# A change to a kernel

A Trainium2 kernel in Tile. Each change is traced through the code before it is run; then its result is given, and at the end why.

## The inputs

From the reference program:

~~~python
D_MODEL = 1024
BATCH = 1
SEQ = 1024
DEPTH = 1
HGRN_EXPAND = 128
HGRN_WIDTH = D_MODEL
HGRN_HEADS = HGRN_WIDTH // HGRN_EXPAND
HGRN_HEAD_V = HGRN_WIDTH // HGRN_HEADS
HGRN_CHUNK = 16
POOL_WINDOWS = (2, 4, 8, 16)
POOL_GROUPS = len(POOL_WINDOWS)
POOL_WIDTH = D_MODEL
POOL_GROUP_DIM = POOL_WIDTH // POOL_GROUPS
D_FF = 4 * D_MODEL
IN_COLS = 4 * HGRN_WIDTH + POOL_WIDTH + 2 * D_MODEL
DEEPNORM_ALPHA = (2.0 * DEPTH) ** 0.25
DEEPNORM_BETA = (8.0 * DEPTH) ** -0.25
LN_EPS = 1e-5
RMS_EPS = 1e-6
kernel_name = "hgrn2_multiscale_pool_gated_hybrid_deepnorm"
_drawn_inputs = setup_inputs
def setup_inputs(seed: int = 0) -> dict:
    key = jax.random.key(seed)
    ks = jax.random.split(key, 15)
    f32 = jnp.float32
    nrm = lambda k, s: jax.random.normal(k, s, f32)
    return {
        "x": nrm(ks[0], (BATCH, SEQ, D_MODEL)),
        "w_in": nrm(ks[1], (DEPTH, D_MODEL, IN_COLS)) * D_MODEL ** -0.5,
        "lb_logits": nrm(ks[2], (DEPTH + 1, HGRN_WIDTH)) * 0.5,
        "hgrn_norm_g": 1.0 + 0.05 * nrm(ks[3], (DEPTH, HGRN_WIDTH)),
        "w_a": nrm(ks[4], (DEPTH, HGRN_WIDTH, D_MODEL)) * HGRN_WIDTH ** -0.5,
        "w_pool": nrm(ks[5], (DEPTH, POOL_GROUPS, POOL_GROUP_DIM, POOL_GROUP_DIM)) * POOL_GROUP_DIM ** -0.5,
        "pool_scale": 1.0 + 0.05 * nrm(ks[6], (DEPTH, POOL_WIDTH)),
        "w_out": nrm(ks[7], (DEPTH, D_MODEL, D_MODEL)) * (D_MODEL ** -0.5) * DEEPNORM_BETA,
        "ln1_g": 1.0 + 0.05 * nrm(ks[8], (DEPTH, D_MODEL)),
        "ln1_b": 0.02 * nrm(ks[9], (DEPTH, D_MODEL)),
        "w_up": nrm(ks[10], (DEPTH, D_MODEL, D_FF)) * D_MODEL ** -0.5,
        "w_down": nrm(ks[11], (DEPTH, D_FF, D_MODEL)) * (D_FF ** -0.5) * DEEPNORM_BETA,
        "ln2_g": 1.0 + 0.05 * nrm(ks[12], (DEPTH, D_MODEL)),
        "ln2_b": 0.02 * nrm(ks[13], (DEPTH, D_MODEL)),
    }
def setup_inputs(seed=0):
    import zlib
    import numpy as np
    out = dict(_drawn_inputs(seed))
    spreads = {}
    factors = {'lb_logits': 6.24, 'hgrn_norm_g': 8.0, 'pool_scale': 4.593, 'ln1_b': 2.727, 'ln2_b': 2.755}
    for name, (base, spread) in spreads.items():
        noise = np.random.default_rng([zlib.crc32(name.encode()), seed]).standard_normal(out[name].shape)
        drawn = base * np.exp(spread * noise) if base else spread * noise
        out[name] = __import__('jax').numpy.asarray(drawn.astype(out[name].dtype))
    for name, factor in factors.items():
        out[name] = (out[name] * factor).astype(out[name].dtype)
    return out
~~~

## The kernel

This version passes the check below.

~~~python
import math
from contextlib import ExitStack, nullcontext
import concourse.bass as bass
import concourse.tile as tile
from concourse import mybir
from concourse.masks import make_identity
from concourse._compat import with_exitstack
F32 = mybir.dt.float32
F32R = mybir.dt.float32r
U32 = mybir.dt.uint32
AF = mybir.ActivationFunctionType
ALU = mybir.AluOpType
_TC = dict(schedule_with_timeline_sim=True)
P = 128
S = 1024
D = 1024
FF = 4096
KT = D // P
HEADS = 8
HALF = 512
CH = HALF // P
SUB = 16
NB = HALF // SUB
HALO = 16
LINE = 16
NW = 10
PRIO_LAST = 3000
QUARTER = HALF // 2
PRIO = 60
WINDOWS = (2, 4, 8, 16)
ALPHA = 2.0 ** 0.25
LN_EPS = 1e-5
RMS_EPS = 1e-6
QSCALE = float(P) ** -0.5
PSUM = bass.MemoryType.PSUM
@with_exitstack
def tile_hybrid_block(
    ctx: ExitStack,
    tc: tile.TileContext,
    x: bass.AP,
    w_in: bass.AP,
    lb_logits: bass.AP,
    hgrn_norm_g: bass.AP,
    w_a: bass.AP,
    w_pool: bass.AP,
    pool_scale: bass.AP,
    w_out: bass.AP,
    ln1_g: bass.AP,
    ln1_b: bass.AP,
    w_up: bass.AP,
    w_down: bass.AP,
    ln2_g: bass.AP,
    ln2_b: bass.AP,
    out: bass.AP,
):
    nc = tc.nc
    V, A, G, PE = nc.vector, nc.scalar, nc.gpsimd, nc.tensor
    x2, out2 = x[0], out[0]
    w_in, w_a, w_out, w_up, w_down, w_pool = (
        t[0] for t in (w_in, w_a, w_out, w_up, w_down, w_pool)
    )
    const = ctx.enter_context(tc.tile_pool(name="const", bufs=1))
    pp = ctx.enter_context(tc.tile_pool(name="pp", bufs=4, space=PSUM))
    hd = ctx.enter_context(tc.tile_pool(name="hd", bufs=1, space=bass.MemoryType.DRAM))
    stat = ctx.enter_context(tc.tile_pool(name="stat", bufs=1))
    pad = ctx.enter_context(tc.tile_pool(name="pad", bufs=1, side="right"))
    G.memset(pad.tile([P, 24], F32, name="pad_top"), 0.0)
    rows_scope, w_scope = ExitStack(), ExitStack()
    act = ctx.enter_context(tc.tile_pool(name="act", bufs=28))
    seq = [0]
    def nm(s):
        seq[0] += 1
        return f"{s}_{seq[0]}"
    def act_tile():
        return act.tile([P, 2, HALF], F32R, tag="act", name=nm("act"))
    def ps_tile(tag="pj", bufs=4):
        return pp.tile([P, HALF], F32, tag=tag, name=nm("ps_" + tag), bufs=bufs)
    def f(t):
        return t.bitcast(F32)
    def mm3(ps, terms):
        n = len(terms)
        for i, (wh, wl, xh, xl) in enumerate(terms):
            PE.matmul(ps, wh, xh, start=i == 0, stop=False)
            PE.matmul(ps, wh, xl, start=False, stop=False)
            PE.matmul(ps, wl, xh, start=False, stop=i == n - 1)
    def split_act(src):
        t = act_tile()
        hi, lo = t[:, 0], t[:, 1]
        A.copy(hi, src)
        V.tensor_sub(lo, src, f(hi))
        return hi, lo
    def split(src, tile_of):
        hi, lo = tile_of(), tile_of()
        A.copy(hi, src)
        V.tensor_sub(lo, src, f(hi))
        return hi, lo
    def split_into(t, src):
        A.copy(t[:, 0], src)
        V.tensor_sub(t[:, 1], src, f(t[:, 0]))
    ident = const.tile([P, P], F32, name="ident")
    make_identity(nc, ident)
    cmask = const.tile([P, P], F32, name="cmask")
    G.memset(cmask, 1.0)
    G.affine_select(
        out=cmask, in_=cmask, compare_op=ALU.is_ge, fill=0.0, base=0,
        pattern=[[1, P]], channel_multiplier=-1,
    )
    eps_rms = const.tile([P, 1], F32, name="eps_rms")
    G.memset(eps_rms, RMS_EPS)
    eps_ln = const.tile([P, 1], F32, name="eps_ln")
    G.memset(eps_ln, LN_EPS)
    inv_n = const.tile([P, HALO], F32, name="inv_n")
    for i in range(HALO):
        G.memset(inv_n[:, i : i + 1], 1.0 / (i + 1))
    r = [None] * 8
    xp = {name: [None] * CH for name in ("a11", "a12", "a22", "s1", "s2", "s3", "s4")}
    def transposed_parts(tiles, off, name, kp, tag):
        ps = ps_tile(tag, 2)
        for c in range(CH):
            PE.transpose(ps[:, c * P : (c + 1) * P], tiles[c][:, off + kp * P : off + (kp + 1) * P], ident)
        xp[name][kp] = act_tile()
        split_into(xp[name][kp], ps)
    def row_sums(t):
        a11, a12 = r[t - CH][:, :HALF], r[t - CH][:, HALF:]
        a21, a22 = r[t][:, :HALF], r[t][:, HALF:]
        s1 = s1_rows[t - CH]
        V.tensor_add(s1, a21, a22)
        V.tensor_sub(a21, a11, a21)
        V.tensor_sub(a11, s1, a11)
        V.tensor_sub(a12, a12, a11)
    def first_tokens(*names):
        for name in names:
            for kp in range(CH):
                transposed_parts(r[:CH], HALF if name == "a12" else 0, name, kp, "tr")
    def second_tokens(name, *tags):
        where = dict(s2=(r[:CH], 0), s3=(r[CH:], 0), s1=(s1_rows, 0), a22=(r[CH:], HALF), s4=(r[:CH], HALF))
        tiles, off = where[name]
        for kp in range(CH):
            transposed_parts(tiles, off, name, kp, tags[kp % len(tags)])
    def prod(ps, w, name, first):
        wh, wl = w
        for k in range(CH):
            th, tl = xp[name][k][:, 0], xp[name][k][:, 1]
            PE.matmul(ps, wh[:, k], th, start=first and k == 0, stop=False, skip_group_check=True)
            PE.matmul(ps, wh[:, k], tl, start=False, stop=False, skip_group_check=True)
            PE.matmul(ps, wl[:, k], th, start=False, stop=k == CH - 1, skip_group_check=True)
    def raw_tile():
        return wq.tile([P, CH, 2, P], F32, tag="raw", name=nm("raw"), bufs=2)
    def w_blocks(src, c1, c2, tile_of=raw_tile):
        raw = tile_of(), tile_of()
        def load(*which):
            for kh in range(2):
                rows_of = src[kh * HALF : (kh + 1) * HALF, :].rearrange("(k p) c -> p k c", p=P)
                if c2 == c1 + P and len(which) == 2:
                    done = nc.sync.dma_start(
                        out=raw[kh].rearrange("p k n c -> p k (n c)"), in_=rows_of[:, :, c1 : c1 + 2 * P]
                    )
                else:
                    for n in which:
                        c = (c1, c2)[n]
                        done = nc.sync.dma_start(out=raw[kh][:, :, n], in_=rows_of[:, :, c : c + P])
            return done
        return raw, load
    def loaded_blocks(*args):
        raw, load = w_blocks(*args)
        load(0, 1)
        return raw
    def w_tile():
        return wq.tile([P, CH, P], F32R, tag="w", name=nm("w"), bufs=NW)
    def w_part(src):
        return split(src, w_tile)
    def w_diff(a, b):
        t = wq.tile([P, CH, P], F32, tag="t", name=nm("t"), bufs=2)
        V.tensor_sub(t, a, b)
        return t
    n_c = [0]
    def c_wide():
        n_c[0] += 1
        pool, n = (wq, 2) if n_c[0] % 3 == 0 else (ca, 4)
        return pool.tile([P, HALF + 2 * HALO], F32, tag="c", name=nm("c"), bufs=n)[:, : HALO + HALF]
    def c_tile():
        return c_wide()[:, HALO:]
    def pair(raw, rooms, takes, pz_tag="pj", twin=False):
        b11, b12, b21, b22 = (raw[kh][:, :, n] for kh in range(2) for n in range(2))
        c, ps = {}, {}
        def copied(room, ps):
            t = room()
            A.copy(t, ps)
            return t
        def added(t, ps):
            V.tensor_add(t, t, ps)
            return t
        def t3():
            c["t"] = w_diff(b22, b12)
            return w_part(c["t"])
        def t2():
            V.tensor_add(c["t"], c["t"], b11)
            return w_part(c["t"])
        def t4():
            V.tensor_sub(c["t"], b21, c["t"])
            return w_part(c["t"])
        def t1():
            return w_part(w_diff(b12, b11))
        def p1(w):
            ps["a"] = ps_tile()
            prod(ps["a"], w, "a11", True)
            c[11] = copied(rooms[0], ps["a"])
        def p2(w):
            ps["c"] = ps_tile()
            prod(ps["c"], w, "a12", True)
        def p7(w):
            ps["z"] = ps_tile(pz_tag, 4 if pz_tag == "pj" else 2)
            prod(ps["z"], w, "s3", True)
            with tc.high_priority(PRIO):
                takes[0](added(c[11], ps["c"]))
                c[22] = copied(rooms[2], ps["z"])
        def p6(w):
            prod(ps["a"], w, "s2", False)
            with tc.high_priority(PRIO):
                c[21] = copied(rooms[1], ps["a"])
        def p4(w):
            prod(ps["z"], w, "a22", False)
            with tc.high_priority(PRIO):
                takes[2](added(c[21], ps["z"]))
        def p5(w):
            prod(ps["a"], w, "s1", False)
            with tc.high_priority(PRIO):
                takes[3](added(c[22], ps["a"]))
        def p3(w):
            prod(ps["a"], w, "s4", False)
            with tc.high_priority(PRIO):
                takes[1](ps["a"])
        def t0():
            return w_part(b11)
        def b_21():
            return w_part(b21)
        def b_22():
            return w_part(b22)
        return (
            ((t0,), ((t0, p1),)),
            ((b_21,), ((b_21, p2),)),
            ((t3, t2), ((t2, p6), (t3, p7))),
            ((t4, t1) if twin else (t1, t4), ((t1, p5), (t4, p4))),
            ((b_22,), ((b_22, p3),)),
        )
    def run(*pairs, made=()):
        for i, steps in enumerate(zip(*pairs)):
            made_now = list(made[i]) if made else []
            if made_now:
                made_now.pop(0)()
            ws = [{operand: operand() for operand in operands} for operands, _ in steps]
            for n in range(len(ws[0])):
                if made_now:
                    made_now.pop(0)()
                for w, (_, products) in zip(ws, steps):
                    operand, product = products[n]
                    product(w[operand])
    def later(*names):
        return [lambda name=name: second_tokens(name, "tr") for name in names]
    MADE = later("s3", "s1"), later("a22", "s4"), ()
    ca = ctx.enter_context(tc.tile_pool(name="ca", bufs=4, reuse_waits="tile"))
    s1_rows = [None] * CH
    wq = w_scope.enter_context(tc.tile_pool(name="wq", bufs=1, side="right", reuse_waits="tile"))
    with tc.tile_pool(name="xr", bufs=8, side="right", reuse_waits="tile") as xr:
        prm_r = xr.tile([32, P], F32, tag="prm", name="prm_r", bufs=1)
        nc.scalar.dma_start(out=prm_r[0:16, :], in_=lb_logits.rearrange("l (j p) -> (l j) p", p=P))
        nc.scalar.dma_start(out=prm_r[16:24, :], in_=hgrn_norm_g[0].rearrange("(j p) -> j p", p=P))
        nc.scalar.dma_start(out=prm_r[24:32, :], in_=pool_scale[0].rearrange("(j p) -> j p", p=P))
        for t in range(8):
            r[t] = xr.tile([P, D], F32, tag="xr", name=nm("xr"))
        s1_rows[:] = [xr.tile([P, HALF], F32, tag="s1", name=nm("s1"), bufs=CH) for _ in range(CH)]
        def load_x(t, i):
            w = slice(i * HALF, (i + 1) * HALF)
            nc.sync.dma_start(out=r[t][:, w], in_=x2[t * P : (t + 1) * P, w])
        blocks = [
            w_blocks(w_in, 0, D),
            w_blocks(w_in, 2 * D, 3 * D, lambda: xr.tile([P, CH, 2, P], F32, tag="raw", name=nm("raw"), bufs=2)),
        ]
        given = [[None] * 4 for _ in range(2)]
        def keep(n, i):
            def take(src):
                given[n][i] = src
            return take
        pairs = [
            pair(raw, (c_tile,) * 3, [keep(n, i) for i in range(4)], "hg", True) for n, (raw, _) in enumerate(blocks)
        ]
        for i in range(2):
            for t in range(CH):
                load_x(t, i)
            blocks[i][1](0)
        for t in range(CH, 8):
            for i in range(2):
                load_x(t, i)
        for _, load in blocks:
            load(1)
        for i, name in enumerate(("a11", "a12")):
            first_tokens(name)
            run(*(p[i : i + 1] for p in pairs))
        prm = const.tile([P, 32], F32, name="prm")
        ps = ps_tile("tr", 2)
        PE.transpose(ps[:, 0:32], prm_r, ident[0:32, 0:32])
        V.tensor_copy(prm, ps[:, 0:32])
        for t in range(CH, 8):
            row_sums(t)
        second_tokens("s2", "tr", "hg")
        run(*(p[2:] for p in pairs), made=MADE)
    g_col, pscale = prm[:, 16:24], prm[:, 24:32]
    lb = const.tile([P, 8], F32, name="lb")
    one_lb = const.tile([P, 8], F32, name="one_lb")
    e01 = const.tile([P, 16], F32, name="e01")
    V.tensor_max(lb, prm[:, 0:8], prm[:, 8:16])
    V.tensor_sub(e01[:, 0:8], prm[:, 0:8], lb)
    V.tensor_sub(e01[:, 8:16], prm[:, 8:16], lb)
    A.activation(e01, e01, AF.Exp)
    V.tensor_add(lb, e01[:, 0:8], e01[:, 8:16])
    V.reciprocal(lb, lb)
    V.tensor_mul(lb, lb, e01[:, 0:8])
    V.tensor_scalar(one_lb, lb, -1.0, 1.0, ALU.mult, ALU.add)
    def dram(name, width=HALF):
        return hd.tile([P, width], F32, tag=name, name=name)
    od = [[dram(f"o{h}_{u}") for u in range(2)] for h in range(HEADS)]
    gad = [[dram(f"ga{j}_{u}") for u in range(2)] for j in range(8)]
    gbd = [[dram(f"gb{j}_{u}") for u in range(2)] for j in range(8)]
    pod = [[dram(f"po{j}_{u}") for u in range(2)] for j in range(8)]
    merged = [[None] * KT for _ in range(2)]
    os = [[None] * KT for _ in range(2)]
    def raw_rows(src, k2, cc):
        raw = raw_tile().rearrange("p k n c -> p (k n c)").rearrange("p (k c) -> p k c", c=HALF)
        rows_of = src[k2 * P : (k2 + 2) * P, cc * HALF : (cc + 1) * HALF].rearrange("(k p) c -> p k c", p=P)
        nc.sync.dma_start(out=raw, in_=rows_of)
        return raw
    def row_tile():
        return w_tile().rearrange("p k c -> p (k c)")
    def loaded(src, tile_of):
        t = tile_of()
        nc.sync.dma_start(out=t, in_=src)
        return t
    def load_o(u, k):
        if os[u][k] is None:
            os[u][k] = split_act(loaded(od[k][u], c_tile))
    def mixed(u, jh):
        banks = [ps_tile() for _ in range(CH)]
        for k2 in range(0, KT, 2):
            raw = raw_rows(w_a, k2, jh)
            for k in (k2, k2 + 1):
                wh, wl = split(raw[:, k - k2], row_tile)
                load_o(u, k)
                o = os[u][k]
                for j in range(CH):
                    w = slice(j * P, (j + 1) * P)
                    for i, (a, b) in enumerate(((wh, o[0]), (wh, o[1]), (wl, o[0]))):
                        PE.matmul(
                            banks[j], a[:, w], b, start=k == 0 and i == 0, stop=k == KT - 1 and i == 2,
                            skip_group_check=True,
                        )
        return banks
    with tc.tile_pool(name="tmp", bufs=1, side="right", reuse_waits="tile") as tmp:
        starts = tmp.tile([P, NB // 2, SUB], F32, name="starts")
        G.memset(starts, 0.0)
        G.memset(starts[:, :, 0:1], 1.0)
        att = [tmp.tile([P, CH, P], F32, name=f"att{i}") for i in range(1)]
        for t in att:
            G.memset(t, 0.0)
        def tt(tag, bufs=1):
            return tmp.tile([P, HALF], F32, tag=tag, name=nm(tag), bufs=bufs)
        def small(tag, shape, bufs=2):
            n = math.prod(shape[1:])
            t = tmp.tile([P, max(n, LINE)], F32, tag=tag, name=nm(tag), bufs=bufs)[:, :n]
            return t if len(shape) == 2 else t.rearrange("p (a b) -> p a b", b=shape[2])
        def head_inputs(h):
            fs, qs, og, vs = ([None, None] for _ in range(4))
            def room(ring, tag):
                ring[1] = tt(tag, 3)
                return ring[1]
            def take_f(u):
                def take(src):
                    t = fs[u] = fs[u] or tt("f", 3)
                    A.activation(t, src, AF.Sigmoid)
                    A.activation(t, t, AF.Identity, bias=lb[:, h : h + 1], scale=one_lb[:, h : h + 1])
                return take
            def take_q(u):
                def take(src):
                    t = qs[u] = tt("q", 3)
                    A.activation(t, src, AF.Sigmoid)
                    V.scalar_tensor_tensor(t, src, QSCALE, t, ALU.mult, ALU.mult)
                return take
            def take_og(u):
                def take(src):
                    t = og[u] = og[u] or tt("og", 3)
                    A.activation(t, src, AF.Sigmoid)
                return take
            def take_v(u):
                def take(src):
                    ps = ps_tile("tr", 2)
                    for c in range(CH):
                        PE.transpose(ps[:, c * P : (c + 1) * P], src[:, c * P : (c + 1) * P], ident)
                    vs[u] = tmp.tile([P, CH, P], F32, tag="v", name=nm("v"), bufs=3)
                    A.copy(vs[u].rearrange("p c d -> p (c d)"), ps)
                return take
            takes = (take_q(0), take_f(0), take_q(1), take_f(1)), (take_v(0), take_og(0), take_v(1), take_og(1))
            if h == 0:
                for ts, srcs in zip(takes, given):
                    for i in (0, 2, 3, 1):
                        ts[i](srcs[i])
            else:
                run(pair(loaded_blocks(w_in, h * P, D + h * P), (c_tile, c_tile, lambda: room(fs, "f")), takes[0]))
                raw = loaded_blocks(w_in, 2 * D + h * P, 3 * D + h * P)
                run(pair(raw, (c_tile, c_tile, lambda: room(og, "og")), takes[1]))
            return fs, qs, og, vs
        def gates(j):
            spare = j == KT - 1
            rooms = [lambda tag=tag: tt(tag, 3) for tag in ("q", "f", "og")] if spare else (c_tile,) * 3
            def take(dst, src=None):
                def put(t):
                    s = (tt("v", 3) if spare else c_tile()) if src else t
                    A.activation(s, t, AF.Sigmoid)
                    nc.sync.dma_start(out=dst, in_=s)
                return put
            run(pair(
                loaded_blocks(w_in, 5 * D + j * P, 6 * D + j * P), rooms,
                (take(gad[j][0]), take(gbd[j][0], True), take(gad[j][1]), take(gbd[j][1])),
            ))
        def pooled(g):
            j, win = 2 * g, WINDOWS[g]
            def mean(c, u):
                for lo in (QUARTER, 0):
                    pv = c[:, lo : lo + HALO + QUARTER]
                    cur = pv
                    for lev in range(g + 1):
                        s = 1 << lev
                        nx = small("pA" if lev % 2 == 0 else "pC", [P, HALO + QUARTER + HALO], 1)[:, : HALO + QUARTER]
                        V.tensor_add(nx[:, 2 * s - 1 :], cur[:, 2 * s - 1 :], cur[:, s - 1 : HALO + QUARTER - s])
                        cur = nx
                    n = HALO
                    if u == 0 and lo == 0:
                        n += win - 1
                        V.tensor_mul(cur[:, HALO:n], cur[:, HALO:n], inv_n[:, : win - 1])
                        V.tensor_sub(pv[:, HALO:n], cur[:, HALO:n], pv[:, HALO:n])
                    V.scalar_tensor_tensor(pv[:, n:], cur[:, n:], 1.0 / win, pv[:, n:], ALU.mult, ALU.subtract)
            def put(c, i, u):
                nc.sync.dma_start(out=pod[j + i][u], in_=c[:, HALO:])
            wide = [[None, None], [None, None]]
            before = small("bef", [P, HALO])
            def room(i, u):
                wide[i][u] = c_wide()
                return wide[i][u][:, HALO:]
            def first(c, i):
                G.memset(c[:, :HALO], 0.0)
                mean(c, 0)
                put(c, i, 0)
            def second(c, i):
                mean(c, 1)
                put(c, i, 1)
            def take_11(_):
                c = wide[0][0]
                A.copy(before, c[:, HALF:])
                first(c, 0)
            def take_21(_):
                c = wide[0][1]
                A.copy(c[:, :HALO], before)
                second(c, 0)
            def take_12(ps):
                c, c22 = c_wide(), wide[1][1]
                A.copy(c[:, HALO:], ps)
                A.copy(c22[:, :HALO], c[:, HALF:])
                first(c, 1)
                second(c22, 1)
            run(pair(
                loaded_blocks(w_in, 4 * D + j * P, 4 * D + (j + 1) * P),
                (lambda: room(0, 0), lambda: room(0, 1), lambda: room(1, 1)), (take_11, take_12, take_21, lambda _: None),
            ))
        def blk(t):
            return t.rearrange("p (b s) -> p b s", s=SUB)
        def pairs_of(t):
            return t.rearrange("p (b e s) -> p b e s", e=2, s=SUB)
        def half64(t, e):
            return t.rearrange("p (c e b s) -> p c e b s", e=2, b=2, s=2 * SUB)[:, :, e]
        def bc(a, shape):
            return a.unsqueeze(len(a.shape)).to_broadcast(shape)
        def hgrn(h, u, ft, q, v, og, state):
            fd = tt("tA")
            for i in range(2):
                w = slice(i * QUARTER, (i + 1) * QUARTER)
                V.tensor_tensor_scan(fd[:, w], starts.rearrange("p b s -> p (b s)"), ft[:, w], 1.0, ALU.max, ALU.mult)
            k = ft
            A.activation(k, ft, AF.Identity, bias=cmask[:, P - 1 : P], scale=-1.0)
            r = tt("tC")
            for i in range(CH):
                w = slice(i * P, (i + 1) * P)
                V.reciprocal(r[:, w], fd[:, w])
            T = small("T", [P, NB])
            G.tensor_copy(T, blk(fd)[:, :, SUB - 1])
            T2 = T.rearrange("p (b e) -> p b e", e=2)
            p32 = small("p32", [P, CH, 4])
            p32f = p32.rearrange("p c b -> p (c b)")
            G.tensor_mul(p32f, T2[:, :, 0], T2[:, :, 1])
            p64 = small("p64", [P, CH, 2])
            p32p = p32f.rearrange("p (b e) -> p b e", e=2)
            G.tensor_mul(p64.rearrange("p c e -> p (c e)"), p32p[:, :, 0], p32p[:, :, 1])
            dec = small("dec", [P, CH])
            G.tensor_mul(dec, p64[:, :, 0], p64[:, :, 1])
            eq = small("eq", [P, CH, 4])
            G.memset(eq[:, :, 0:1], 1.0)
            G.tensor_copy(eq[:, :, 1], p32[:, :, 0])
            G.tensor_copy(eq[:, :, 2], p64[:, :, 0])
            G.tensor_mul(eq[:, :, 3], p64[:, :, 0], p32[:, :, 2])
            ek = small("ek", [P, CH, 4])
            G.memset(ek[:, :, 3:4], 1.0)
            G.tensor_copy(ek[:, :, 2], p32[:, :, 3])
            G.tensor_copy(ek[:, :, 1], p64[:, :, 1])
            G.tensor_mul(ek[:, :, 0], p64[:, :, 1], p32[:, :, 1])
            V.tensor_mul(q, q, fd)
            kc = tt("tD")
            V.tensor_mul(kc, k, r)
            kr = tt("tE")
            V.tensor_mul(blk(kr), blk(kc), bc(T, [P, NB, SUB]))
            A.copy(pairs_of(kc)[:, :, 0], pairs_of(kr)[:, :, 0])
            qc = tt("tF")
            A.copy(pairs_of(qc)[:, :, 1], pairs_of(q)[:, :, 1])
            V.tensor_mul(
                pairs_of(qc)[:, :, 0], pairs_of(q)[:, :, 0],
                bc(pairs_of(r)[:, :, 0, SUB - 1], [P, NB // 2, SUB]),
            )
            V.tensor_mul(pairs_of(q)[:, :, 1], pairs_of(q)[:, :, 1], bc(T2[:, :, 0], [P, NB // 2, SUB]))
            V.tensor_mul(pairs_of(kr)[:, :, 0], pairs_of(kr)[:, :, 0], bc(T2[:, :, 1], [P, NB // 2, SUB]))
            q64 = tmp.tile([P, CH, 2, 32], F32, tag="q64", name=nm("q64"))
            k64 = tmp.tile([P, CH, 2, 32], F32, tag="k64", name=nm("k64"))
            A.copy(q64[:, :, 0], half64(q, 1)[:, :, 0])
            V.tensor_mul(q64[:, :, 1], half64(q, 1)[:, :, 1], bc(p32[:, :, 2], [P, CH, 32]))
            A.copy(k64[:, :, 1], half64(kr, 0)[:, :, 1])
            V.tensor_mul(k64[:, :, 0], half64(kr, 0)[:, :, 0], bc(p32[:, :, 1], [P, CH, 32]))
            qi = tt("tA")
            b32 = lambda t: t.rearrange("p (b s) -> p b s", s=32)
            V.tensor_mul(b32(qi), b32(q), bc(eq.rearrange("p c b -> p (c b)"), [P, 16, 32]))
            ke = tt("tC")
            V.tensor_mul(b32(ke), b32(kr), bc(ek.rearrange("p c b -> p (c b)"), [P, 16, 32]))
            pt = ps_tile("tr", 2)
            for c in range(CH):
                PE.transpose(pt[:, c * P : (c + 1) * P], ke[:, c * P : (c + 1) * P], ident)
            ket = tt("tH")
            A.copy(ket, pt)
            ds = ps_tile("hg", 2)
            for c in range(CH):
                PE.matmul(ds[:, c * P : (c + 1) * P], ket[:, c * P : (c + 1) * P], v[:, c], start=True, stop=True)
            st = tt("st", 2)
            for c in range(CH):
                o = st[:, c * P : (c + 1) * P]
                if state is None and c == 0:
                    V.tensor_copy(o, ds[:, 0:P])
                else:
                    prev = state[:, 3 * P :] if c == 0 else st[:, (c - 1) * P : c * P]
                    V.scalar_tensor_tensor(o, prev, dec[:, c : c + 1], ds[:, c * P : (c + 1) * P], ALU.mult, ALU.add)
            sc = ps_tile("hg", 2)
            for c in range(CH):
                w = slice(c * P, (c + 1) * P)
                PE.matmul(sc[:, w], kc[:, w], qc[:, w], start=True, stop=True)
            for c in range(CH):
                PE.matmul(
                    sc[0:64, c * P + 64 : (c + 1) * P],
                    k64[:, c].rearrange("p a b -> p (a b)"),
                    q64[:, c].rearrange("p a b -> p (a b)"),
                    start=True, stop=True,
                )
            for c in range(CH):
                for b in (0, 2):
                    lo = c * P + b * 32
                    PE.matmul(
                        sc[b * 32 : b * 32 + 32, lo + 32 : lo + 64],
                        kr[:, lo : lo + 32], q[:, lo + 32 : lo + 64], start=True, stop=True,
                    )
            at = att[(2 * h + u) % 1]
            V.copy_predicated(
                at, cmask.bitcast(U32).unsqueeze(1).to_broadcast([P, CH, P]),
                sc.rearrange("p (c t) -> p c t", t=P),
            )
            o = ps_tile("hg", 2)
            for c in range(CH):
                w = slice(c * P, (c + 1) * P)
                first = state is None and c == 0
                PE.matmul(o[:, w], at[:, c], v[:, c], start=True, stop=first)
                if not first:
                    prev = state[:, 3 * P :] if c == 0 else st[:, (c - 1) * P : c * P]
                    PE.matmul(o[:, w], qi[:, w], prev, start=False, stop=True)
            ss = small("ss", [P, CH])
            on = tt("tH")
            for c in range(CH):
                w = slice(c * P, (c + 1) * P)
                A.activation(on[:, w], o[:, w], AF.Square, accum_out=ss[:, c : c + 1])
            A.activation(ss, ss, AF.Sqrt, bias=eps_rms, scale=1.0 / P)
            V.reciprocal(ss, ss)
            for c in range(CH):
                w = slice(c * P, (c + 1) * P)
                A.activation(on[:, w], o[:, w], AF.Copy, scale=ss[:, c : c + 1])
            pt = ps_tile("tr", 2)
            for c in range(CH):
                PE.transpose(pt[:, c * P : (c + 1) * P], on[:, c * P : (c + 1) * P], ident)
            V.scalar_tensor_tensor(og, pt, g_col[:, h : h + 1], og, ALU.mult, ALU.mult)
            if h < HEADS - 1:
                nc.sync.dma_start(out=od[h][u], in_=og)
            else:
                os[u][h] = split_act(og)
            return st
        EXTRAS = {(h, 1): (("pooled", h),) for h in range(4)}
        EXTRAS.update({(h, 1): (("gates", h - 4),) for h in (4, 5)})
        EXTRAS[6, 1] = ("gates", 2), ("gates", 3)
        EXTRAS[7, 0] = tuple(("gates", j) for j in range(4, 8))
        nxt = head_inputs(0)
        for h in range(HEADS):
            fs, qs, og, vs = nxt
            state = None
            for u in range(2):
                with tc.high_priority(PRIO_LAST) if (h, u) == (HEADS - 1, 1) else nullcontext():
                    state = hgrn(h, u, fs[u], qs[u], vs[u], og[u], state)
                if h + 1 < HEADS and u:
                    nxt = head_inputs(h + 1)
                for what, j in EXTRAS.get((h, u), ()):
                    dict(gates=gates, pooled=pooled)[what](j)
                if (h, u) == (HEADS - 1, 0):
                    banks = mixed(0, 0)
    with tc.tile_pool(name="mg", bufs=1, side="right", reuse_waits="tile") as mg:
        def mg_tile(tag, bufs):
            return lambda: mg.tile([P, HALF], F32, tag=tag, name=nm(tag), bufs=bufs)
        wps = [None] * 4
        for u in range(2):
            for jh in range(2):
                if u or jh:
                    banks = mixed(u, jh)
                if (u, jh) == (0, 1):
                    for k in range(KT):
                        load_o(1, k)
                gs = []
                for g in (2 * jh, 2 * jh + 1):
                    if wps[g] is None:
                        raw = mg.tile([P, 2, 2 * P], F32, tag="praw", name=nm("praw"), bufs=1)
                        nc.sync.dma_start(out=raw, in_=w_pool[g].rearrange("(k p) c -> p k c", p=P))
                        wps[g] = split(raw, lambda: mg.tile([P, 2, 2 * P], F32R, tag="wps", name=nm("wps"), bufs=8))
                    pl = [split_act(loaded(pod[2 * g + i][u], c_tile)) for i in range(2)]
                    wh, wl = wps[g]
                    for i in range(2):
                        w = slice(i * P, (i + 1) * P)
                        ps = ps_tile("hg", 2)
                        mm3(ps, [(wh[:, c, w], wl[:, c, w], *pl[c]) for c in range(2)])
                        j = 2 * g + i
                        gs.append(loaded(gbd[j][u], mg_tile("gb", 6)))
                        V.scalar_tensor_tensor(gs[-1], ps, pscale[:, j : j + 1], gs[-1], ALU.mult, ALU.mult)
                for j in range(CH):
                    t = loaded(gad[jh * CH + j][u], mg_tile("ga", 4))
                    V.tensor_mul(t, t, banks[j])
                    V.tensor_add(t, t, gs[j])
                    merged[u][jh * CH + j] = split_act(t)
    rows = rows_scope.enter_context(tc.tile_pool(name="rows", bufs=8, reuse_waits="tile"))
    def stats(t, cc, st):
        V.bn_stats(st[:, cc], t[:, cc * HALF : (cc + 1) * HALF])
    def layer_norm(t, st, gamma, beta, fast=0):
        mv = stat.tile([P, 4], F32, tag="lmv", name=nm("lmv"), bufs=4)
        mean, rstd = mv[:, 0:1], mv[:, 2:3]
        V.bn_aggr(mv[:, 0:2], st)
        A.activation(rstd, mv[:, 1:2], AF.Sqrt, bias=eps_ln)
        if fast:
            parts = [slice(i, i + D // fast) for i in range(0, D, D // fast)]
            for w in parts:
                V.scalar_tensor_tensor(t[:, w], t[:, w], mean, gamma[:, w], ALU.subtract, ALU.mult)
            V.reciprocal(rstd, rstd)
            for w in parts:
                V.scalar_tensor_tensor(t[:, w], t[:, w], rstd, beta[:, w], ALU.mult, ALU.add)
            return
        V.reciprocal(rstd, rstd)
        V.tensor_scalar(mv[:, 3:4], mean, rstd, -1.0, ALU.mult, ALU.mult)
        A.activation(t, t, AF.Identity, bias=mv[:, 3:4], scale=rstd)
        V.tensor_mul(t, t, gamma)
        G.tensor_add(t, t, beta)
    def stat_tile():
        return stat.tile([P, 2, 6], F32, tag="lst", name=nm("lst"), bufs=8)
    def ln_params(tile_of, *srcs):
        out = []
        for src in srcs:
            out.append(tile_of())
            nc.scalar.dma_start(out=out[-1], in_=src.to_broadcast([P, D]))
        return out
    NP = FF // P // 2
    hid = [[hd.tile([P, HALF], F32, tag=f"h{i}_{s}", name=f"h{i}_{s}") for s in range(7)] for i in range(NP)]
    xd = [hd.tile([P, D], F32, tag=f"x{t}", name=f"x{t}") for t in range(8)]
    s1_rows[:] = [c_tile() for _ in range(CH)]
    with tc.tile_pool(name="wo", bufs=1, side="right", reuse_waits="tile") as mp:
        st1 = [None] * 8
        wo = []
        for cc in range(2):
            for k2 in range(0, KT, 2):
                raw = raw_rows(w_out, k2, cc)
                for k in range(2):
                    n = len(wo)
                    if n < NW // 2:
                        hi, lo = row_tile(), row_tile()
                    else:
                        t = act_tile() if n < 12 else mp.tile([P, 2, HALF], F32R, tag="wo", name=nm("wo"), bufs=4)
                        hi, lo = t[:, 0], t[:, 1]
                    A.copy(hi, raw[:, k])
                    V.tensor_sub(lo, raw[:, k], f(hi))
                    wo.append((hi, lo))
            if cc == 0:
                g1, b1 = ln_params(lambda: f(act_tile()).rearrange("p a b -> p (a b)"), ln1_g, ln1_b)
        def mix(t, cc):
            u, c = divmod(t, CH)
            if cc == 0:
                r[t] = rows.tile([P, D], F32, tag="rows", name=nm("r"))
                st1[t] = stat_tile()
                nc.sync.dma_start(out=r[t], in_=x2[t * P : (t + 1) * P, :])
            ps = ps_tile()
            w = slice(c * P, (c + 1) * P)
            mm3(ps, [(merged[u][k][0][:, w], merged[u][k][1][:, w], *wo[cc * KT + k]) for k in range(KT)])
            rc = r[t][:, cc * HALF : (cc + 1) * HALF]
            V.scalar_tensor_tensor(rc, rc, ALPHA, ps, ALU.mult, ALU.add)
            stats(r[t], cc, st1[t])
            if cc == 1:
                layer_norm(r[t], st1[t], g1, b1, 2 if t >= 6 else 0)
                for i in range(2 if t == 7 else 1):
                    w = slice(i * HALF, (i + 1) * HALF) if t == 7 else slice(0, D)
                    nc.sync.dma_start(out=xd[t][:, w], in_=r[t][:, w])
                if u:
                    row_sums(t)
        for cc in range(2):
            for t in range(CH):
                mix(t, cc)
        first_tokens("a11", "a12")
        for t in range(CH, 8):
            for cc in range(2):
                mix(t, cc)
    M = 4
    def down_rows(b, out):
        rows_of = w_down[b * M * 2 * P : (b + 1) * M * 2 * P, :].rearrange("(n s p) c -> s p n c", s=2, p=P)
        def load(s, n, behind):
            with tc.issue_after(behind.ins):
                nc.sync.dma_start(out=out[s][:, n : n + 2], in_=rows_of[s][:, n : n + 2])
        return [lambda behind, s=s, n=n: load(s, n, behind) for s in range(2) for n in range(0, M, 2)]
    with tc.tile_pool(name="up", bufs=1, side="right", reuse_waits="tile") as up:
        n_c[0] = 0
        def c_wide():
            n_c[0] += 1
            pool, n = ((ca, 4), (up, 4), (ca, 4), (up, 4), (wq, 2))[n_c[0] % 5]
            return pool.tile([P, HALF + 2 * HALO], F32, tag="c", name=nm("c"), bufs=n)[:, : HALO + HALF]
        def up_raw_tile():
            return up.tile([P, CH, 2, P], F32, tag="raw", name=nm("raw"), bufs=2)
        def relu2(t, src):
            A.activation(t, src, AF.Relu)
            A.activation(t, t, AF.Square)
            return t
        def units(i, raw):
            h = [None] * 4
            def put(slot, t):
                nc.sync.dma_start(out=hid[i][slot], in_=t)
            def take(n):
                def take(src):
                    h[n] = relu2(c_tile() if n == 1 else src, src)
                return take
            def last(src):
                take(1)(src)
                h11, h12, h21, h22 = h
                s1 = c_tile()
                V.tensor_add(s1, h21, h22)
                put(4, s1)
                put(3, h22)
                V.tensor_sub(h21, h11, h21)
                put(5, h21)
                put(0, h11)
                s2 = c_tile()
                V.tensor_sub(s2, s1, h11)
                put(2, s2)
                s4 = c_tile()
                V.tensor_sub(s4, h12, s2)
                put(1, h12)
                put(6, s4)
            return pair(raw, (c_tile,) * 3, (take(0), last, take(2), take(3)), "hg", i < 2)
        def up_blocks(i):
            return w_blocks(w_up, i * 2 * P, i * 2 * P + P, up_raw_tile if i % 2 else raw_tile)
        blocks = [up_blocks(i) for i in range(2)]
        for _, load in blocks:
            load(0, 1)
        pairs = [units(i, raw) for i, (raw, _) in enumerate(blocks)]
        run(*(p[:2] for p in pairs))
        second_tokens("s2", "tr", "hg")
        run(*(p[2:] for p in pairs), made=MADE)
        rows_scope.close()
        fw = ctx.enter_context(tc.tile_pool(name="fw", bufs=1, reuse_waits="tile"))
        ws0 = [fw.tile([P, M, D], F32, tag="draw", name=nm("draw"), bufs=2) for _ in range(2)]
        for i in range(2, NP):
            raw, load = up_blocks(i)
            w_load = load(0, 1)
            if i == NP - 2:
                for part in down_rows(0, ws0):
                    part(w_load)
            run(units(i, raw))
        def high_low(tile_of):
            return tile_of(), tile_of()
        hf = [f(act_tile()) for _ in range(2)]
        dh = [high_low(act_tile) for _ in range(4)]
        dw = [high_low(act_tile) for _ in range(4)]
        t1, t2 = f(act_tile()), [f(act_tile()) for _ in range(2)]
        touched, h_load = set(), []
        def turn(ring):
            ring.append(ring.pop(0))
            return ring[-1]
        def add_to(t, n, ps):
            y = r[t][:, n * HALF : (n + 1) * HALF]
            if (t, n) not in touched:
                V.scalar_tensor_tensor(y, y, ALPHA, ps, ALU.mult, ALU.add)
                touched.add((t, n))
            else:
                V.tensor_add(y, y, ps)
        def quarters(ws, g):
            return [ws[s][:, g * 2 : g * 2 + 2, n * HALF : (n + 1) * HALF] for s in range(2) for n in range(2)]
        def parts(hi, lo, src):
            A.copy(hi, src)
            V.tensor_sub(lo, src, f(hi))
            return hi, lo
        steps = (
            ("p1", 0, 1, True, (0, 0)), ("p7", 5, 0, True, (1, 1)), ("p6", 2, 1, False, (1, 0)),
            ("p4", 3, 0, False, (1, 0)), ("p5", 4, 1, False, (1, 1)), ("p3", 6, 1, False, (0, 1)),
            ("p2", 1, 0, True, (0, 0)),
        )
        NBLK = NP // M
        banks = [[ps_tile() for _ in range(CH)], [ps_tile(tag, 2) for tag in ("hg", "hg", "tr", "tr")]]
        ws = ws0
        def down_step(b, name, slot, chain, fresh):
            ops = []
            for g in range(2):
                h, (hh, hl), (wh, wl) = turn(hf), turn(dh), turn(dw)
                for p in range(2):
                    h_load[:] = [nc.sync.dma_start(out=h[:, p], in_=hid[b * M + g * 2 + p][slot])]
                b11, b12, b21, b22 = quarters(ws, g)
                if name == "p7":
                    V.tensor_sub(t2[g], b22, b12)
                elif name == "p6":
                    V.tensor_add(t2[g], t2[g], b11)
                elif name == "p4":
                    V.tensor_sub(t2[g], b21, t2[g])
                elif name == "p5":
                    V.tensor_sub(t1, b12, b11)
                src = dict(p1=b11, p2=b21, p7=t2[g], p6=t2[g], p4=t2[g], p5=t1, p3=b22)[name]
                ops.append((*parts(hh, hl, h), *parts(wh, wl, src)))
            for c in range(CH):
                ps = banks[1 - chain][c]
                w = slice(c * P, (c + 1) * P)
                for n in range(M):
                    hh, hl, wh, wl = (t[:, n % 2] for t in ops[n // 2])
                    PE.matmul(ps, hh[:, w], wh, start=fresh and n == 0, stop=False, skip_group_check=True)
                    PE.matmul(ps, hh[:, w], wl, start=False, stop=False, skip_group_check=True)
                    PE.matmul(ps, hl[:, w], wh, start=False, stop=n == M - 1, skip_group_check=True)
                yield c, ps
        def load_y(u):
            for t in range(u * CH, u * CH + CH):
                r[t] = (
                    f(act_tile()).rearrange("p a b -> p (a b)") if t < 7 else dr.tile([P, D], F32, tag="y7", name="y7")
                )
                nc.gpsimd.dma_start(out=r[t], in_=xd[t])
        name, slot, chain, fresh, (u, nh) = steps[0]
        done = list(down_step(0, name, slot, chain, fresh))
        load_y(0)
        for c, ps in done:
            add_to(c, nh, ps)
    def last_norm(t):
        mv = stat.tile([P, 4], F32, tag="lmv", name=nm("lmv"), bufs=4)
        if t == CH - 1:
            V.bn_aggr(mv[:, 0:2], st1[t])
            A.activation(mv[:, 2:3], mv[:, 1:2], AF.Sqrt, bias=eps_ln)
        else:
            junk = dr.tile([P, D], F32, tag="junk", name=nm("junk"))
            A.activation(junk, r[t], AF.Copy, accum_out=mv[:, 3:4])
            A.activation(mv[:, 0:1], mv[:, 3:4], AF.Copy, scale=-1.0 / D)
            A.activation(junk, r[t], AF.Square, bias=mv[:, 0:1], accum_out=mv[:, 1:2])
            A.activation(mv[:, 2:3], mv[:, 1:2], AF.Sqrt, bias=eps_ln, scale=1.0 / D)
        n = 2 if t == CH - 1 else 1
        parts = [slice(i, i + D // n) for i in range(0, D, D // n)]
        for w in parts:
            op = ALU.subtract if t == CH - 1 else ALU.add
            V.scalar_tensor_tensor(r[t][:, w], r[t][:, w], mv[:, 0:1], g2[:, w], op, ALU.mult)
        V.reciprocal(mv[:, 2:3], mv[:, 2:3])
        for w, eng in zip(parts, (nc.sync, nc.scalar)):
            V.scalar_tensor_tensor(r[t][:, w], r[t][:, w], mv[:, 2:3], b2[:, w], ALU.mult, ALU.add)
            eng.dma_start(out=out2[t * P : (t + 1) * P, w], in_=r[t][:, w])
    w_scope.close()
    dr = ctx.enter_context(tc.tile_pool(name="dr", bufs=1, side="right", reuse_waits="tile"))
    hf.append(dr.tile([P, 2, HALF], F32, tag="hf", name=nm("hf")))
    load_y(1)
    for b in range(NBLK):
        if b:
            ws = ws_nxt
        last = b == NBLK - 1
        for i, (name, slot, chain, fresh, (u, nh)) in enumerate(steps):
            if b == 0 and i == 0:
                continue
            if i == 2 and not last:
                ws_nxt = [(fw if b % 2 else dr).tile([P, M, D], F32, tag="draw", name=nm("draw"), bufs=2) for _ in range(2)]
                draws = down_rows(b + 1, ws_nxt)
            if i > 2 and not last and draws:
                draws.pop(0)(h_load[0])
            if i == 2 and last:
                g2, b2 = ln_params(lambda: dr.tile([P, D], F32, tag="ln", name=nm("ln"), bufs=2), ln2_g, ln2_b)
            for c, ps in down_step(b, name, slot, chain, fresh):
                t = u * CH + c
                add_to(t, nh, ps)
                if last and t == CH - 1 and name in ("p3", "p2"):
                    if name == "p3":
                        st1[t] = stat_tile()
                    stats(r[t], nh, st1[t])
                if last and name in ("p5", "p2"):
                    last_norm(t)
_INS = [
    "x", "w_in", "lb_logits", "hgrn_norm_g", "w_a", "w_pool", "pool_scale", "w_out",
    "ln1_g", "ln1_b", "w_up", "w_down", "ln2_g", "ln2_b",
]
_OUTS = [((1, 1024, 1024), "float32")]
def kernel(**inputs):
    import numpy as _np
    import concourse.bacc as _bacc
    import concourse.tile as _tile
    from concourse import mybir as _mybir
    from concourse.bass_utils import run_bass_kernel_spmd as _run
    nc = _bacc.Bacc("TRN2", target_bir_lowering=False, num_devices=1)
    arrays, args = {}, []
    for name in _INS:
        a = _np.ascontiguousarray(inputs[name])
        arrays[f"in_{name}_dram"] = a
        args.append(nc.dram_tensor(f"in_{name}_dram", a.shape, _mybir.dt.from_np(a.dtype), kind="ExternalInput").ap())
    for i, (shape, dtype) in enumerate(_OUTS):
        dt = _mybir.dt.from_np(_np.dtype(dtype))
        args.append(nc.dram_tensor(f"out_{i}_dram", shape, dt, kind="ExternalOutput").ap())
    with _tile.TileContext(nc, **_TC) as tc:
        tile_hybrid_block(tc, *args)
    r = _run(nc, [arrays], core_ids=[0])
    got = tuple(r.results[0][f"out_{i}_dram"] for i in range(len(_OUTS)))
    return got[0]
~~~

## The check

Each version is built for the chip and then run in the instruction-level simulator with its race detector on. The run must end, and the outputs must be finite and agree with the reference within bounds. A version can fail by a data race, a semaphore race, a deadlock, NaN or inf, wrong values, a read of memory that it has not written, or a refusal by the build. The simulator fills memory that was never written with NaN and refuses most reads of bytes that still belong to an earlier tile. Tile gives a tile its slot at its first write; tiles of one tag take their slots in the order in which the code first writes them, while other ready work may be reordered; a deadlock over slots is found when the kernel is built.

## Change 1, to the kernel above

~~~diff
--- before.py
+++ after.py
@@ -552,9 +552,6 @@
                     V.scalar_tensor_tensor(o, prev, dec[:, c : c + 1], ds[:, c * P : (c + 1) * P], ALU.mult, ALU.add)
             sc = ps_tile("hg", 2)
             for c in range(CH):
-                w = slice(c * P, (c + 1) * P)
-                PE.matmul(sc[:, w], kc[:, w], qc[:, w], start=True, stop=True)
-            for c in range(CH):
                 PE.matmul(
                     sc[0:64, c * P + 64 : (c + 1) * P],
                     k64[:, c].rearrange("p a b -> p (a b)"),
@@ -562,6 +559,9 @@
                     start=True, stop=True,
                 )
             for c in range(CH):
+                for b in range(4):
+                    w = slice(c * P + b * 32, c * P + b * 32 + 32)
+                    PE.matmul(sc[b * 32 : b * 32 + 32, w], kc[:, w], qc[:, w], start=True, stop=True)
                 for b in (0, 2):
                     lo = c * P + b * 32
                     PE.matmul(
~~~

### Trace

1. The diff, in its order.
 - Hunk 1 removes the first loop over `c`, which held `PE.matmul(sc[:, w], kc[:, w], qc[:, w], start=True, stop=True)`. It wrote all 128 partitions and all 128 columns of each chunk of `sc`, a [128, 512] fp32 tile, tag "hg", one 2 KiB PSUM bank.
 - The k64/q64 loop text is unchanged, and it now comes first after `sc = ps_tile("hg", 2)`.
 - Hunk 2 adds, in the last loop, for `b` in 0..3, a matmul of `kc[:, w]` by `qc[:, w]` with `w` 32 wide, into `sc[b * 32 : b * 32 + 32, w]`. No tag, pool, SBUF tile or semaphore is altered.

2. Operand shapes of the added matmul. Stationary `kc[:, w]` is [128, 32], moving `qc[:, w]` is [128, 32], so the output is 32 by 32. For c=0: b=0 gives partitions 0-31, columns 0-31; b=1 gives 32-63, columns 32-63; b=3 gives 96-127, columns 96-127. For c=2, b=1 gives columns 288-319; for c=3, b=3 gives columns 480-511. The Trainium skill's TensorE page puts column tiles at output partitions 0, 32, 64 and 96, so these starts are legal. Contraction is over all 128 partitions, so no separate row tiles are involved. This closes.

3. Does `start=True` in a shared bank destroy anything? The PSUM page of the Trainium skill says that the first matmul flag clears bits, not data, over the bank and the written quadrants. Every group in `sc` is a single matmul with `start=True, stop=True`, so no open partial sum can lose its bits. Closed.

4. Does the new order change which value survives? Formerly the full product came first and the two special products overwrote it. Now, for c=0:
 - k64 writes partitions 0-63, columns 64-127.
 - The added matmuls write (0-31, 0-31), (32-63, 32-63), (64-95, 64-95), (96-127, 96-127).
 - kr, with b=0, writes (0-31, 32-63); with b=2, `lo` = 64, it writes (64-95, 96-127).
 None overlap, so no order between them matters. The diagonal blocks have the same sums as before, since each output element depends only on one column of `kc` and one of `qc`.

5. Is every element that the mask selects written? `cmask` keeps column minus partition >= 0. In 32-blocks (row, column) that is (0,0), (1,1), (2,2), (3,3), (0,1), (2,3), and (0,2), (0,3), (1,2), (1,3). The four diagonal blocks come from the added matmuls, the next two from kr, the last four from k64. All ten are covered, so the values chosen for `at` would be right. The zeros elsewhere in `at` come from `G.memset(t, 0.0)`.

6. What of the other six blocks: (1,0), (2,0), (2,1), (3,0), (3,1), (3,2)? For c=0 these are partitions 32-63 columns 0-31, partitions 64-127 columns 0-63, and partitions 96-127 columns 64-95. Only the removed matmul wrote them. For c=3 the same holds at columns 384 onward, for instance partitions 96-127 columns 448-479. That is 6 of 16 blocks per chunk, unwritten in this tile.

7. Does anything read them? The reader is `V.copy_predicated(at, cmask..., sc.rearrange("p (c t) -> p c t", t=P))`. Its data operand is the full [128, 4, 128] view of `sc`. The predicate decides what is stored into `at`; it does not shorten the access pattern of the source. So VectorE reads all 512 columns on all 128 partitions, including the six blocks.

8. Whose bytes are they? "hg" has two slots. At h=0, u=0 the ring has already served `second_tokens("s2", "tr", "hg")` and the `ps["z"]` tiles of the first pairs, then `ds`. `sc` takes a slot at its first write, now the k64 matmul, and only the written blocks become its own. The six blocks still hold an earlier tile's data, which the check refuses to have read. No memset of `sc` exists to close this. It happens at the first `hgrn` call, and again in all sixteen.

9. Remaining places: `o` and the later products read `at`, `v`, `qi` and the state, none altered. The PE-to-VectorE dependency on `sc` is still drawn by Tile from the tile accesses, so no new bank conflict follows. PSUM space is unchanged.

10. Weighing: the arithmetic is complete for the masked result, and operands are legal. The one fault is the full-width read of `sc` over six unwritten blocks per chunk, met on every schedule at the first head. Were the source read judged only where the mask is set, the values would agree; the stated check refuses reads of stale bytes, so the forecast is a refused read in `copy_predicated`.

Verdict before the run: it reads memory that it has not written, or goes out of bounds (chance of passing: 9 in 100).

### Result

The version read memory that it had not written, or went out of bounds.

~~~text
RuntimeError: Attempt to read data for psum tensor ps_hg_147_839 (id: 40) accessed memory that's potentially conflicting with
  - ps_hg_86_474 (line 77, id: 27)
~~~

## Trying a fix

Steps 6 to 8 found this fault. ps_hg_147_839 (id 40) is likely the `sc` that `copy_predicated` reads full width; ps_hg_86_474 (id 27), allocated at line 77, is the earlier "hg" tile whose bytes remain in the six unwritten blocks. A zero fill of `sc` supplies them.

~~~diff
--- before.py
+++ after.py
@@ -552,4 +552,5 @@
                     V.scalar_tensor_tensor(o, prev, dec[:, c : c + 1], ds[:, c * P : (c + 1) * P], ALU.mult, ALU.add)
             sc = ps_tile("hg", 2)
+            V.memset(sc, 0.0)
             for c in range(CH):
                 PE.matmul(
~~~

The fill writes all 512 columns on 128 partitions, so the full read meets only bytes of `sc`. Each later matmul has `start=True` and overwrites its block, after a dependency on the fill. The mask discards the six zero blocks. The slot is now first written by VectorE, in the same "hg" order, with no extra space; a slot deadlock or a disagreement over written bits is the small remaining risk. Chance of passing: 90 in 100.

The patched version passed the check.

The run confirms that filling `sc` removes the refused read, and that the values agree; the patched version was not run on a chip. All sixteen blocks per chunk are now written, so the check has nothing to refuse. The fill only quiets the check: by the code, the mask discards the six blocks whether they hold zeros or earlier bytes, so `at` gets the same values. TensorE's first product into `sc` now waits for a VectorE write that also covers the ten blocks written again later. Four predicated copies, each limited to one 32-row band and its written columns, would be another place to mend; no run tested that.

## Why change 1 failed

The deciding rule is the check's: a predicate limits what is stored, and does not narrow the source pattern that is read. The message reports a refused read of a "hg" tile without naming the instruction, and the patched run, which differs only in the fill of `sc`, ties it to that tile. Before the change, the product over each whole chunk wrote every block of `sc`, so the full-width read met only its own bytes.

By the code, a chip would likely give the same `at`: `cmask` is zero throughout the six blocks, so `at` keeps its memset zeros there. That was not run.

The trace in hindsight. The forecast was right. Step 7 decided it, by separating what the predicate stores from what the operand reads; steps 6 and 8 supplied the unwritten blocks and their earlier owner. The result settles step 10's open doubt: the source is judged over its whole pattern, not where the mask is set. Step 5's claim of right values was not tested by the first run; the patched version bears it out, since its fill adds zeros in blocks that the mask discards and the outputs agree. No second fault showed.

To carry over. When a full-tile product is narrowed to the blocks a mask selects, list the blocks still written and compare them with the whole source pattern of the masked reader, since this check tests that entire pattern.
